# A change to a kernel

A Trainium2 kernel in Tile for eight cores. Each change is traced through the code before it is run; then its result is given, and at the end why.

## The inputs

From the reference program:

~~~python
D_MODEL = 1024
BATCH = 1
SEQ = 1024
DEPTH = 1
HEAD_DIM = 64
ROT_DIM = HEAD_DIM // 4
ROPE_THETA = 500000.0
NSA_HEADS = 8
NSA_KV_GROUPS = 2
NSA_HPG = NSA_HEADS // NSA_KV_GROUPS
CMP_BLOCK = 32
CMP_STRIDE = 16
CMP_HIDDEN = 256
SLC_BLOCK = 64
SLC_TOPK = 16
WINDOW = 512
NSA_QBLOCK = 64
FORCED_SCORE = 1e4
HGRN_HEADS = 4
HGRN_DK = 64
HGRN_DV = 64
HGRN_CHUNK = 64
MEM_HEADS = 4
MEM_TOKENS = 256
NSA_WIDTH = NSA_HEADS * HEAD_DIM
NSA_KV_WIDTH = NSA_KV_GROUPS * HEAD_DIM
HGRN_WIDTH = HGRN_HEADS * HGRN_DK
MEM_WIDTH = MEM_HEADS * HEAD_DIM
MIX_WIDTH = NSA_WIDTH + HGRN_WIDTH + MEM_WIDTH
IN_SIZES = (NSA_WIDTH, NSA_KV_WIDTH, NSA_KV_WIDTH, NSA_KV_WIDTH, NSA_KV_WIDTH, NSA_KV_WIDTH, NSA_KV_WIDTH,
            3 * NSA_HEADS, HGRN_WIDTH, HGRN_WIDTH, HGRN_WIDTH, HGRN_WIDTH, MEM_WIDTH)
IN_WIDTH = sum(IN_SIZES)
D_FF = 2816
EPS = 1e-6
MASK_VALUE = -1e30
kernel_name = "hybrid_nsa_hgrn2_memory_macaron"
~~~

The reference program's inputs, by name, type and shape, before any split over the cores:

~~~text
x: bfloat16 [1, 1024, 1024]
mem: bfloat16 [1, 256, 1024]
ffn1_norm: bfloat16 [1, 1024]
ffn1_w_gate: bfloat16 [1, 1024, 2816]
ffn1_w_up: bfloat16 [1, 1024, 2816]
ffn1_w_down: bfloat16 [1, 2816, 1024]
mix_norm: bfloat16 [1, 1024]
w_in: bfloat16 [1, 1024, 2584]
w_out: bfloat16 [1, 1024, 1024]
nsa_q_norm: bfloat16 [1, 64]
nsa_k_norm: bfloat16 [1, 64]
cmp_pos_k: bfloat16 [1, 32, 64]
cmp_w1_k: bfloat16 [1, 2048, 256]
cmp_w2_k: bfloat16 [1, 256, 64]
cmp_pos_v: bfloat16 [1, 32, 64]
cmp_w1_v: bfloat16 [1, 2048, 256]
cmp_w2_v: bfloat16 [1, 256, 64]
nsa_out_norm: bfloat16 [1, 512]
hgrn_lb_logits: bfloat16 [2, 256]
hgrn_out_norm: bfloat16 [1, 256]
mem_norm: bfloat16 [1, 1024]
mem_w_k: bfloat16 [1, 1024, 256]
mem_w_v: bfloat16 [1, 1024, 256]
mem_q_norm: bfloat16 [1, 64]
mem_k_norm: bfloat16 [1, 64]
mem_out_norm: bfloat16 [1, 256]
ffn2_norm: bfloat16 [1, 1024]
ffn2_w_gate: bfloat16 [1, 1024, 2816]
ffn2_w_up: bfloat16 [1, 1024, 2816]
ffn2_w_down: bfloat16 [1, 2816, 1024]
~~~

## The kernel

This version passes the check below. Parts that the changes do not touch are left out, as marked.

~~~python
from contextlib import ExitStack
import numpy as np
import ml_dtypes
import concourse.bass as bass
from concourse import mybir
F32 = mybir.dt.float32
F16 = mybir.dt.float16
BF16 = mybir.dt.bfloat16
U16 = mybir.dt.uint16
ACT = mybir.ActivationFunctionType
ALU = mybir.AluOpType
AX = mybir.AxisListType
D = 1024
# ... lines 14 to 18 left out
GROUPS = [list(range(8))]
C_K, C_V, PW1 = 0, 256, 516
C_T, C_S, PW2 = 0, 128, 388
# ... lines 22 to 28 left out
def _consts():
# ... lines 30 to 34 left out
    id16 = np.eye(128, dtype=np.float16)
    pos = np.arange(1024, dtype=np.float32)
# ... lines 37 to 58 left out
    for li, L in enumerate([64, 32, 16]):
# ... lines 60 to 71 left out
def _body(tc, nc, ins, outs, es):
    pid = nc.partition_id()
    C = {k: nc.inline_tensor(v, name="c_" + k) for k, v in _consts().items()}
    cp = es.enter_context(tc.sbuf_pool(name="const", bufs=1))
# ... lines 76 to 79 left out
    V, S, G, T = nc.vector, nc.scalar, nc.gpsimd, nc.tensor
    E_ = mybir.EngineType
    es.enter_context(tc.manual_schedule(engines={E_.PE, E_.Activation, E_.DVE, E_.Pool, E_.SP}))
    def bank(shape, dt=F32):
        return pb.tile(shape, dt, name="bank", tag="bank")
# ... lines 85 to 87 left out
    id16 = fix[:, 0:128].bitcast(F16)
    masks = fix[:, 128:768].bitcast(BF16)
    idb, m_own, m_far, m_ownT, m_farT = [masks[:, j * 128:(j + 1) * 128] for j in range(5)]
# ... lines 91 to 93 left out
    hgain = cp.tile([128, 4, 64], BF16, name="hgains")
# ... lines 95 to 100 left out
    ksa = op.tile([97, 2, 9, 128], F16, name="ksa")
    kwa = op.tile([97, 2, 5, 128], F16, name="kwa")
# ... lines 103 to 119 left out
    for j, nm in enumerate(["mix_norm", "ffn2_norm", "mem_norm"]):
        nc.gpsimd.dma_start(out=vecs[8 * j + 8:8 * j + 16, :], in_=ins[nm][0].rearrange("(a b) -> a b", b=128))
    for r0, n, nm in [(32, 4, "nsa_out_norm"), (36, 2, "hgrn_out_norm"), (38, 2, "mem_out_norm")]:
        nc.gpsimd.dma_start(out=vecs[r0:r0 + n, :], in_=ins[nm][0].rearrange("(a b) -> a b", b=128))
    nc.gpsimd.dma_start(out=vecs[40:44, :], in_=ins["hgrn_lb_logits"][:, :].rearrange("l (a b) -> (l a) b", b=128))
    for j, nm in enumerate(["nsa_q_norm", "nsa_k_norm", "mem_q_norm", "mem_k_norm"]):
# ... lines 126 to 130 left out
    ones = cp.tile([128, 128], F32, name="ones")
# ... lines 132 to 136 left out
        S.activation(dst, ss, ACT.Ln, bias=epsb[:dst.shape[0], 0:1], scale=1.0 / n)
        S.activation(dst, dst, ACT.Exp, scale=-0.5)
# ... lines 139 to 143 left out
        V.tensor_tensor_reduce(out=junk[:, :n], in0=src, in1=src, scale=1.0, scalar=0.0, op0=ALU.mult, op1=ALU.add, accum_out=dst)
# ... lines 145 to 164 left out
    FT = [(0, 128), (128, 128), (256, 96)]
    aT1 = ep.tile([128, 3, 8, 128], F16, name="aT1")
    def up_mm(hf, fi):
        sl = slice(4 * hf, 4 * hf + 4)
        f0, fw = FT[fi]
# ... lines 170 to 174 left out
    def up_act(hf, fi, pg, pu):
        sl = slice(4 * hf, 4 * hf + 4)
        f0, fw = FT[fi]
# ... lines 178 to 199 left out
    def chunk():
        return wp.tile([128, 8, 512], BF16, name="wchunk", tag="wchunk")
# ... lines 202 to 217 left out
    w1, w2, pos = {}, {}, {}
    for a in "kv":
# ... lines 220 to 223 left out
        pos[a] = cp.tile([16, 128], BF16, name="pos" + a)
        nc.sync.dma_start(out=pos[a][:], in_=ins["cmp_pos_" + a][0].rearrange("(k l) d -> k (l d)", l=2))
    w_ig = win_tile(1816, 512)
# ... lines 227 to 235 left out
    qA = op.tile([97, 8, 128], F16, name="qA")
# ... lines 237 to 243 left out
    def scaled_T(src, r, mul, gcol, dst, ks, evac=("V", "A")):
        dg = a2.tile([128, 128], F16, name="dg")
        V.tensor_scalar(dg[:], id16, r, mul, ALU.mult, ALU.mult)
        plain_T(src, dg[:], gcol, dst, ks, evac)
    def plain_T(src, dg, gcol, dst, ks, evac=("V", "A")):
        ks = list(ks)
        for i in range(0, len(ks), 4):
            kk = ks[i:i + 4]
            n = len(kk)
            pt = bank([128, 4, 128])
            for j, k in enumerate(kk):
                T.matmul(pt[:, j, :], src[:, k * 128:(k + 1) * 128], dg, start=True, stop=True)
            if evac[(i // 4) % len(evac)] == "V":
                V.tensor_tensor(dst[:, kk[0]:kk[0] + n, :], pt[:, :n, :], gains[:, gcol + kk[0]:gcol + kk[0] + n].unsqueeze(2).to_broadcast([128, n, 128]), ALU.mult)
            else:
                for j, k in enumerate(kk):
                    S.activation(dst[:, k, :], pt[:, j, :], ACT.Copy, scale=gains[:, gcol + k:gcol + k + 1])
    def proj(wt, w, hT):
        ps = bank([128, 512])
        for k in range(8):
            T.matmul(ps[:, :w], hT[:, k, :], wt[:, k, :w], start=k == 0, stop=k == 7)
        return ps
    def rope_to(dst, src, nh):
        t = a2.tile([128, 2, 8, 16], F32, name="ropet")
        bc = lambda a: a.unsqueeze(1).to_broadcast([128, nh, a.shape[1]])
        V.tensor_tensor(t[:, 0, :nh, :], src[:, :, 0:16], bc(rope[:, 0:16]), ALU.mult)
        V.tensor_tensor(t[:, 1, :nh, 0:8], src[:, :, 8:16], bc(rope[:, 16:24]), ALU.mult)
        V.tensor_tensor(t[:, 1, :nh, 8:16], src[:, :, 0:8], bc(rope[:, 24:32]), ALU.mult)
        V.tensor_tensor(dst[:, :, 0:16], t[:, 0, :nh, :], t[:, 1, :nh, :], ALU.add)
    def head_sq(srcs):
        sq = a2.tile([128, 8, 64], F32, name="sq")
        n = 0
        for s_ in srcs:
            m = s_.shape[1]
            S.activation(sq[:, n:n + m, :], s_, ACT.Square)
            n += m
        return sq[:, :n, :]
    def head_fin(sq):
        n = sq.shape[1]
        ss = a2.tile([128, 8], F32, name="hss", bufs=4)
        V.tensor_reduce(ss[:, :n], sq, AX.X, ALU.add)
        rstd_of(ss[:, :n], ss[:, :n], 64)
        return ss[:, :n]
    def hg(j, n):
        return hgain[:, j:j + 1, :].to_broadcast([128, n, 64])
    def bch(r, n):
        return r.unsqueeze(2).to_broadcast([128, n, 64])
    def sigmoid(dst, src):
        S.activation(dst, src, ACT.Relu, bias=c80[:, 0:1])
        S.activation(dst, dst, ACT.Exp, bias=c80[:, 0:1], scale=-1.0)
        S.activation(dst, dst, ACT.Ln, bias=one1[:, 0:1])
        S.activation(dst, dst, ACT.Exp, scale=-1.0)
# ... lines 296 to 304 left out
    def evac(dst, src):
# ... lines 306 to 310 left out
    def down(c0, w):
        pt = piece(part, c0, w)
        m = 512 // w
        for t in range(0, 8, m):
            po = bank([128, m, w])
# ... lines 316 to 320 left out
        with tc.collective(replica_groups=GROUPS, shared_outs=[rc], sems=1) as cc:
            (recv,) = cc.sems
            inc = cc.remote_dma_broadcast_einops(rc, pt, remote_sem=recv, rearrange="R p S f -> S p R f")
            cc.wait_inc(recv, inc, acquire=[rc])
# ... lines 325 to 339 left out
    for t in range(2):
        scaled_T(memx[:, t, :], ssm[:, t:t + 1], 1.0, 24, memh[:, :, t * 128:(t + 1) * 128], range(8))
    down(*PIECES[1])
    down(*PIECES[2])
    def mem_mm(t):
        pk = bank([128, 2, 4, 64])
        for c, wt in enumerate((w_mk, w_mv)):
# ... lines 347 to 349 left out
    def mem_post(t, pk):
        sq = head_sq([pk[:, 0]])
        S.copy(vm[:, t, :, 0:64], pk[:, 1])
        kmf = a2.tile([128, 4, 64], F32, name="kmf")
        V.tensor_tensor(kmf[:], pk[:, 0], hg(3, 4), ALU.mult)
        rm = head_fin(sq)
        kmn = a2.tile([128, 4, 64], F16, name="kmn")
        V.tensor_tensor(kmn[:], kmf[:], bch(rm, 4), ALU.mult)
        return kmn
    def mem_T(t, kmn):
        ptm = bank([64, 4, 128], F16)
        for h in range(4):
            T.transpose(ptm[:, h, :], kmn[:, h, :], id16)
        S.copy(kmT[:, :, t * 128:(t + 1) * 128], ptm[:])
    lbt = op.tile([128, 4], F32, name="lbt")
# ... lines 365 to 370 stand in the diff
    pk1 = mem_mm(1)
    x1_piece(1, *PIECES[1])
    x1_piece(2, *PIECES[2])
    es1.close()
    ap = es.enter_context(tc.sbuf_pool(name="act", bufs=1, reuse_waits="tile"))
    def sum_rstd(ss, n, d):
        r = a2.tile([128, 1], F32, name="r1")
        V.tensor_reduce(r[:], ss[:, 0:n], AX.X, ALU.add)
        rstd_of(r[:], r[:], d)
        return r
    hT = ap.tile([128, 8, 128], F16, name="hT", tag="hT")
    r1 = sum_rstd(ss1, 3, D)
    mem_T(0, kmn0)
    scaled_T(x1s, r1[:, 0:1], 1.0 / ASC, 8, hT, range(8))
    pay1r = ap.tile([128, PW1], U16, name="pay1")
    pay1 = pay1r[:].bitcast(F16)
    ev1r = ap.tile([128, 12, PW1], U16, name="every1")
    every1 = ev1r[:].bitcast(F16)
    vpay = pay1[:, C_V:C_V + 260].rearrange("p (j d) -> p j d", d=65)
    G.memset(vpay[:, :, 64:65], 1.0)
    G.memset(ev1r[:, 0:4, :], 0)
    ps_kv = proj(w_kv, 512, hT)
# ... lines 393 to 395 left out
    sqk = a2.tile([128, 8, 64], F32, name="sq")
    S.activation(sqk[:, 0:2, :], kv3[:, 4:6, :], ACT.Square)
    V.tensor_tensor(kn[:, :, 0, :], kv3[:, 4:6, :], hg(1, 2), ALU.mult)
    ps_kw = proj(w_kw, 280, hT)
    kw3 = ps_kw[:, 0:256].rearrange("p (h d) -> p h d", d=64)
    krc = ap.tile([128, 4, 64], F16, name="krc")
    rope_to(krc[:, 0:2, :], kv3[:, 0:2, :], 2)
    S.activation(sqk[:, 2:4, :], kw3[:, 0:2, :], ACT.Square)
    V.tensor_tensor(kn[:, :, 1, :], kw3[:, 0:2, :], hg(1, 2), ALU.mult)
    psqf = bank([128, 4, 128])
    for j in range(4):
        for k in range(8):
            T.matmul(psqf[:, j, :], w_qf[:, k, j * 128:(j + 1) * 128], hT[:, k, :], start=k == 0, stop=k == 7)
    rk = head_fin(sqk[:, 0:4, :]).rearrange("p (b g) -> p g b", b=2)
    S.copy(vpay[:, 0:2, 0:64], kv3[:, 6:8, :])
    S.copy(vpay[:, 2:4, 0:64], kw3[:, 2:4, :])
    S.copy(krc[:, 0:2, 16:64], kv3[:, 0:2, 16:64])
    S.copy(krc[:, 2:4, :], kv3[:, 2:4, :])
    knf = kn[:].rearrange("p g b d -> p (g b) d")
    rope_to(knf, knf, 4)
    kr = ap.tile([128, 2, 2, 64], F16, name="kr")
    V.tensor_tensor(kr[:], kn[:], rk.unsqueeze(3).to_broadcast([128, 2, 2, 64]), ALU.mult)
# ... lines 418 to 423 stand in the diff
    V.tensor_copy(kpay, ptk[:])
    with tc.collective(replica_groups=GROUPS, shared_outs=[ev1r[:, 4:12, :]], sems=1) as cc:
# ... lines 426 to 478 stand in the diff
    for ai, a in enumerate("kv"):
        for ht in range(2):
            for ab in range(2):
# ... lines 482 to 558 stand in the diff
    ob = ap.tile([128, 8, 64], F32, name="ob")
    mixh = ap.tile([128, D], F16, name="mixh")
    ssy = ap.tile([128, 2], F32, name="ssy")
    ssn = ap.tile([128, 2], F32, name="ssn")
    mT = ap.tile([128, 8, 128], F16, name="mT")
    def bc4(m):
        return m.unsqueeze(1).to_broadcast([128, 4, 128])
    def masked4(mask, lhs, rhs):
        ps = bank([128, 4, 128])
        T.matmul(ps[:], idb, bc4(mask), start=True, stop=True)
# ... lines 569 to 571 left out
    def mx_own(g):
        ps = masked4(m_own, lambda j: qA[:, g * 4 + j, :], lambda j: ksa[:, g, 0, :])
        V.tensor_reduce(mxs[:, g * 4:g * 4 + 4, 0], ps[:], AX.X, ALU.max)
    def mx_sel(g, j, c):
        h = g * 4 + j
        ps = bank([128, 512])
        T.matmul(ps[:], qA[:, h, :], ksa[:, g, 1 + 4 * c:5 + 4 * c, :], start=True, stop=True)
        V.tensor_reduce(mxs[:, h, 1 + c:2 + c], ps[:], AX.X, ALU.max)
    def mx_far(g):
        ps = masked4(m_far, lambda j: qA[:, g * 4 + j, :], lambda j: kwa[:, g, 4, :])
        V.tensor_reduce(mxw[:, g * 4:g * 4 + 4, 0], ps[:], AX.X, ALU.max)
    def mx_win(g, j):
        h = g * 4 + j
        ps = bank([128, 4, 128])
        T.matmul(ps[:], qA[:, h, :], kwa[:, g, 0:4, :], start=True, stop=True)
        T.matmul(ps[:, 0, :], idb, m_own, start=False, stop=True, skip_group_check=True)
        V.tensor_reduce(mxw[:, h, 1:2], ps[:].rearrange("p a b -> p (a b)"), AX.X, ALU.max)
    def mx_fin(g, br):
        qt, mx = ((qS, mxs), (qW, mxw))[br]
        nm = a2.tile([128, 4], F32, name="nm")
# ... lines 592 to 597 stand in the diff
        S.copy(qt[64:68, g * 4:g * 4 + 4, :], pn[64:68])
    def vsl(g, j):
        if j == 0:
            return vpay[:, g, :]
        return every1[:, 3 + j, C_V + g * 65:C_V + g * 65 + 65]
    def vwn(g, j):
        if j == 0:
            return vpay[:, 2 + g, :]
        return vwin[:, j if j < 4 else 0, g, :]
    def p_score(g, br, j):
        qt, kt = ((qS, ksa), (qW, kwa))[br]
        ps = bank([128, 4, 128])
        mask = m_ownT if j == 0 else (m_farT if (br == 1 and j == 4) else None)
        if mask is not None:
            T.matmul(ps[:], idb, bc4(mask), start=True, stop=False)
        T.matmul(ps[:], kt[:, g, j, :], qt[:, g * 4:g * 4 + 4, :], start=mask is None, stop=True)
        P = a2.tile([128, 4, 128], F16, name="P", bufs=4)
        S.activation(P[:], ps[:], ACT.Exp)
        return P
    def p_val(po, g, br, j, P):
        if j == 0:
            T.matmul(po[:].rearrange("p a b -> p (a b)"), id16, zer[:, 0:260], start=True, stop=True, skip_group_check=True)
        vf = (vsl, vwn)[br]
        nt = (9, 5)[br]
        for h in range(4):
            T.matmul(po[:, h, :], P[:, h, :], vf(g, j), start=False, stop=j == nt - 1, skip_group_check=True)
    def p_fin(po, g, br, last):
        ls = a2.tile([128, 4], F32, name="ls")
        V.reciprocal(ls[:], po[:, :, 64])
        V.tensor_tensor(facs[:, 1 + br, g * 4:g * 4 + 4], ls[:], gates[:, g * 4:g * 4 + 4, 1 + br], ALU.mult)
        ot = a2.tile([128, 4, 64], F32, name="ot")
        V.tensor_tensor(ot[:], po[:, :, 0:64], facs[:, 1 + br, g * 4:g * 4 + 4].unsqueeze(2).to_broadcast([128, 4, 64]), ALU.mult)
        if last:
            dst = mixh[:, g * 256:g * 256 + 256]
            V.tensor_tensor(dst.rearrange("p (h d) -> p h d", d=64), ob[:, g * 4:g * 4 + 4, :], ot[:], ALU.add)
# ... lines 633 to 645 stand in the diff
    def mem_q2(qmn):
        ptm = bank([64, 4, 128], F16)
        for h in range(4):
            T.transpose(ptm[:, h, :], qmn[:, h, :], id16)
        qmT = ap.tile([64, 4, 128], F16, name="qmT")
        S.copy(qmT[:], ptm[:])
        return qmT
    nmm = ap.tile([128, 4], F32, name="nmm")
    pm = ap.tile([128, 4, 256], F16, name="pm")
    def mem_s(hp, qmT):
        psm = bank([128, 2, 256])
        for j in range(2):
            T.matmul(psm[:, j, :], qmT[:, hp * 2 + j, :], kmT[:, hp * 2 + j, :], start=True, stop=True)
# ... lines 659 to 670 stand in the diff
                T.matmul(pom[:, h, :], pmT[:, h * 2 + t, :], vm[:, t, h, :], start=t == 0, stop=t == 1)
        return pom
    def mem_fin(pom):
        rl = ap.tile([128, 4], F32, name="rlm")
        V.reciprocal(rl[:], pom[:, :, 64])
        V.tensor_tensor(mixh[:, 768:1024].rearrange("p (a b) -> p a b", b=64), pom[:, :, 0:64], bch(rl[:], 4), ALU.mult)
        sumsq(ssy[:, 1:2], mixh[:, 768:1024], 256)
        rstd_of(ssy[:, 1:2], ssy[:, 1:2], 256)
    AT = ap.tile([128, 4, 128], BF16, name="AT")
    ATv = AT[:].rearrange("s (p h) t -> s p h t", h=2)
    def hg_z():
        E03 = E[:, 0:3, :]
        V.scalar_tensor_tensor(E03, E03, -1.0, E03, ALU.mult, ALU.min)
        S.activation(E[:, 0:5, :], E[:, 0:5, :], ACT.Exp)
        for li, L in enumerate([64, 32, 16]):
            for half, src in ((0, k2), (1, q2)):
                vw = lambda a: a.rearrange("p (n h l) -> p n h l", h=2, l=L)[:, :, half, :]
                G.tensor_tensor(vw(Z[:, li, :]), vw(E[:, li, :]), vw(src), ALU.mult)
        G.tensor_tensor(Z[:, 3, :], E[:, 3, :], q2, ALU.mult)
        G.tensor_tensor(Z[:, 4, :], E[:, 4, :], k2, ALU.mult)
        G.tensor_tensor(Z[:, 5, :], Ex[:, 0, :], q2, ALU.mult)
    def hg_intra(hh):
        r = slice(hh * 64, hh * 64 + 64)
        pA = bank([128, 2, 128])
        T.matmul(pA[:].rearrange("a b c -> a (b c)"), id16, zer[:, 0:256], start=True, stop=True)
        for p in range(2):
            for li, L in enumerate([64, 32, 16]):
                for n in range(64 // L):
                    s0 = 2 * L * n
# ... lines 700 to 711 left out
    smk = ap.tile([128, 7, 128], F32, name="smk", tag="s4", bufs=1)
    def hg_state():
        decm = ap.tile([128, 8, 2], F32, name="decm")
        G.tensor_tensor(decm[:], sev[:, :, 128:130], svt[:, 0:8].unsqueeze(2).to_broadcast([128, 8, 2]), ALU.mult)
        G.tensor_tensor(decm[:], decm[:], svt[:, 8:16].unsqueeze(2).to_broadcast([128, 8, 2]), ALU.add)
        G.memset(wsuf[:, 6, :], 1.0)
        for r in range(5, -1, -1):
            G.tensor_tensor(wsuf[:, r, :], wsuf[:, r + 1, :], decm[:, r + 1, :], ALU.mult)
        G.tensor_tensor(wsuf[:, 0:7, :], wsuf[:, 0:7, :], svt[:, 0:7].unsqueeze(2).to_broadcast([128, 7, 2]), ALU.mult)
        for p in range(2):
            G.tensor_tensor(smk[:, :, p * 64:p * 64 + 64], sev[:, 0:7, p * 64:p * 64 + 64], wsuf[:, 0:7, p:p + 1].to_broadcast([128, 7, 64]), ALU.mult)
    def hg_state2():
        st = ap.tile([128, 128], F32, name="st")
        V.tensor_reduce(st[:], smk[:].rearrange("p r k -> p k r"), AX.X, ALU.add)
        V.tensor_copy(stb[:].rearrange("p a b -> p (a b)"), st[:])
    oh = ap.tile([128, 4, 64], F32, name="oh", tag="s2", bufs=6)
    def hg_out1():
        poh = bank([128, 4, 64])
        for hd in range(4):
            T.matmul(poh[:, hd, :], AT[:, hd, :], vh[:, hd, :], start=True, stop=True)
        ohi = ap.tile([128, 4, 64], F32, name="ohi", tag="s2", bufs=6)
        pois = []
        for hh in range(2):
            poi = bank([128, 2, 64])
            r = slice(hh * 64, hh * 64 + 64)
            for p in range(2):
                T.matmul(poi[:, p, :], Z[r, 5, p * 128:(p + 1) * 128], stb[r, p, :], start=True, stop=True)
            pois.append(poi)
        for hh in range(2):
            S.copy(ohi[:].rearrange("t (p h) v -> t p h v", h=2)[:, :, hh, :], pois[hh][:])
# ... lines 742 to 748 stand in the diff
    hid16 = ap.tile([128, 2, 4, 64], F16, name="hid16")
    sgh = ap.tile([128, 2, 4, 64], F32, name="sgh", tag="s2", bufs=6)
    def cmp_hid():
        eT = ev2[:, :, C_T:C_T + 128].rearrange("p r (h b j n) -> p r h b j n", h=2, b=2, j=4)
        for ht in range(2):
            hv = hid[:, ht].rearrange("p j (r n) -> p j r n", n=8)
            ea = eT[:, :, ht, 0].rearrange("p r j n -> p j r n")
            eb = eT[:, :, ht, 1].rearrange("p r j n -> p j r n")
            G.tensor_tensor(hv[:, :, :, 0:7], ea[:, :, :, 0:7], eb[:, :, :, 1:8], ALU.add)
            G.tensor_tensor(hv[:, :, 0:7, 7], ea[:, :, 0:7, 7], eb[:, :, 1:8, 0], ALU.add)
            G.tensor_copy(hv[:, :, 7, 7], ea[:, :, 7, 7])
    def cmp_sig():
        sigmoid(sgh[:], hid[:])
        V.tensor_tensor(hid16[:], hid[:], sgh[:], ALU.mult)
    vc = ap.tile([64, 2, 64], F16, name="vc")
    kcT = ap.tile([64, 2, 64], F16, name="kcT")
    def cmp_kv():
        pc = bank([64, 4, 64])
        for j in range(4):
            a = "kv"[j // 2]
            for ht in range(2):
                T.matmul(pc[:, j, :], hid16[:, ht, j, :], w2[a][:, ht, :], start=ht == 0, stop=ht == 1)
        sqc = ap.tile([64, 2, 64], F32, name="sqc", tag="s2", bufs=6)
        S.activation(sqc[:], pc[:, 0:2, :], ACT.Square)
# ... lines 773 to 781 stand in the diff
        ptkc = bank([64, 2, 64], F16)
        for g in range(2):
            T.transpose(ptkc[:, g, :], kcn[:, g, :], id16[0:64, 0:64])
        S.copy(kcT[:], ptkc[:])
    pcs = ap.tile([128, 8, 64], F32, name="pcs", tag="s2", bufs=6)
    pc16 = ap.tile([128, 8, 64], F16, name="pc16")
    lc = ap.tile([128, 8], F32, name="lc")
    def cmp_s():
        psc = bank([128, 8, 64])
        T.matmul(psc[:], idb, cmk[:, 0:64].unsqueeze(1).to_broadcast([128, 8, 64]), start=True, stop=True)
        for h in range(8):
            T.matmul(psc[:, h, :], qA[0:64, h, :], kcT[:, h // 4, :], start=False, stop=True, skip_group_check=True)
        mc = ap.tile([128, 8], F32, name="mc")
        V.tensor_reduce(mc[:], psc[:], AX.X, ALU.max)
        V.tensor_tensor(pcs[:], psc[:], bch(mc[:], 8), ALU.subtract)
# ... lines 797 to 889 stand in the diff
        for i, k in enumerate((6, 7, 4, 5)):
            T.matmul(po[c][:], mT[:, k, :], w_o[c][:, k, :], start=i == 0, stop=False)
    scaled_T(mixh, rn[:, 0:1], 1.0, 32, mT, range(4), evac=("V",))
    x2 = ap.tile([128, D], F32, name="x2", tag="s4")
    x2s = ap.tile([128, D], F16, name="x2s", tag="Z")
    ss2 = ap.tile([128, 2], F32, name="ss2")
    for c in range(2):
        cs = slice(c * 512, c * 512 + 512)
        for k in range(4):
            T.matmul(po[c][:], mT[:, k, :], w_o[c][:, k, :], start=False, stop=k == 3)
        V.tensor_tensor(x2[:, cs], po[c][:], x1[:, cs], ALU.add)
        sumsq(ss2[:, c:c + 1], x2[:, cs], 512)
        V.tensor_scalar(x2s[:, cs], x2[:, cs], ASC, None, ALU.mult)
    hT2 = ap.tile([128, 8, 128], F16, name="hT", tag="hT")
    r2 = sum_rstd(ss2, 2, D)
    scaled_T(x2s, r2[:, 0:1], 1.0 / ASC, 16, hT2, range(8))
    aT2 = ap.tile([128, 22, 128], F16, name="aT2", tag="E")
    ft = 0
    for n, tg, tu in up2:
# ... lines 909 to 917 left out
    for pi, (c0, w) in enumerate([(0, 256), (256, 256), (512, 256), (768, 128), (896, 128)]):
        po = bank([128, 512])
# ... lines 920 to 924 left out
        with tc.collective(replica_groups=GROUPS, shared_outs=[ya], sems=1) as cc:
            (recv,) = cc.sems
            inc = cc.remote_dma_broadcast_einops(ya, yb[:], remote_sem=recv, repeat="R p f -> S p R f")
            cc.wait_inc(recv, inc, acquire=[ya])
# ... lines 929 to 931 left out
~~~

## The check

Each version is built for the chip and then run in the instruction-level simulator with its race detector on. The run must end, and the outputs must be finite and agree with the reference within bounds. A version can fail by a data race, a semaphore race, a deadlock, NaN or inf, wrong values, a read of memory that it has not written, or a refusal by the build. The simulator fills memory that was never written with NaN and refuses most reads of bytes that still belong to an earlier tile. Tile gives a tile its slot at its first write; tiles of one tag take their slots in the order in which the code first writes them, while other ready work may be reordered; a deadlock over slots is found when the kernel is built.

## Change 1, to the kernel above

~~~diff
--- before.py
+++ after.py
@@ -365,6 +365,11 @@
     V.tensor_tensor(lbt[:, 0:2], gains[:, 40:42], gains[:, 42:44], ALU.subtract)
     sigmoid(lbt[:, 0:2], lbt[:, 0:2])
     V.tensor_scalar(lbt[:, 2:4], lbt[:, 0:2], -1.0, 1.0, ALU.mult, ALU.add)
+    ppos = bank([128, 2, 16])
+    for ai, a in enumerate("kv"):
+        T.matmul(ppos[:, ai, :], pos[a][:], idb[:16, :16], start=True, stop=True)
+    posT = op.tile([128, 2, 16], F32, name="posT")
+    S.copy(posT[:], ppos[:])
     pk0 = mem_mm(0)
     kmn0 = mem_post(0, pk0)
     x1_piece(0, *PIECES[0])
@@ -418,6 +423,9 @@
     ptk = bank([128, 2, 128], F16)
     for g in range(2):
         T.transpose(ptk[:, g, :], kr[:, g].rearrange("p b d -> p (b d)"), id16)
+    ptc = bank([64, 4, 128], F16)
+    for j in range(4):
+        T.transpose(ptc[:, j, :], krc[:, j, :], id16)
     ps_qa = proj(w_qa, 512, hT)
     qa3 = ps_qa[:].rearrange("p (h d) -> p h d", d=64)
     kpay = pay1[:, C_K:C_K + 256].rearrange("p (g t) -> p g t", g=2)
@@ -426,53 +434,27 @@
         (recv,) = cc.sems
         inc = cc.remote_dma_broadcast_einops(ev1r[:, 4:12, :], pay1r[:], remote_sem=recv, repeat="R p f -> S p R f")
         cc.wait_inc(recv, inc, acquire=[ev1r[:, 4:12, :]])
+    kcab = ap.tile([128, 2, 4, 64], F16, name="kcab")
+    pev = ptc[:].rearrange("p j (n l two) -> p j n l two", l=8, two=2)
+    for ab in range(2):
+        for ai in range(2):
+            for e in range(2):
+                r = slice(64 * e, 64 * e + 64)
+                V.tensor_tensor(kcab[r, ab, 2 * ai:2 * ai + 2, :].rearrange("p j (n l) -> p j n l", l=8),
+                                pev[:, 2 * ai:2 * ai + 2, :, :, e],
+                                posT[r, ai, ab * 8:ab * 8 + 8].unsqueeze(1).unsqueeze(1).to_broadcast([64, 2, 8, 8]), ALU.add)
     V.tensor_copy(ksa[0:64, :, 0, :], kpay[0:64])
     V.tensor_copy(kwa[0:64, :, 0, :], kpay[64:128])
     sgf = ap.tile([128, 4, 128], F32, name="sgf", tag="s2", bufs=6)
     S.activation(sgf[:], psqf[:], ACT.Relu, bias=c80[:, 0:1])
     S.activation(sgf[:], sgf[:], ACT.Exp, bias=c80[:, 0:1], scale=-1.0)
+    sqq = head_sq([qa3])
     S.activation(sgf[:], sgf[:], ACT.Ln, bias=one1[:, 0:1])
-    sqq = head_sq([qa3])
-    S.activation(sgf[:], sgf[:], ACT.Exp, scale=-1.0)
+    gates = ap.tile([128, 8, 3], F32, name="gates")
+    gf = gates[:].rearrange("p h c -> p (h c)")
+    S.copy(gf, ps_kw[:, 256:280])
     qn = ap.tile([128, 8, 64], F32, name="qn", tag="s2", bufs=6)
     V.tensor_tensor(qn[:], qa3, hg(0, 8), ALU.mult)
-    ptc = bank([64, 4, 128], F16)
-    for j in range(4):
-        T.transpose(ptc[:, j, :], krc[:, j, :], id16)
-    ppos = bank([128, 2, 16])
-    for ai, a in enumerate("kv"):
-        T.matmul(ppos[:, ai, :], pos[a][:], idb[:16, :16], start=True, stop=True)
-    rq = head_fin(sqq)
-    rope_to(qn[:], qn[:], 8)
-    ps_ig = proj(w_ig, 512, hT)
-    qr = ap.tile([128, 8, 64], F16, name="qr")
-    V.tensor_tensor(qr[:], qn[:], bch(rq, 8), ALU.mult)
-    posT = ap.tile([128, 2, 16], F16, name="posT")
-    kce = ap.tile([128, 4, 64], F16, name="kce")
-    pev = ptc[:].rearrange("p j (t two) -> p j t two", two=2)
-    S.copy(posT[:], ppos[:])
-    S.copy(kce[0:64], pev[:, :, :, 0])
-    S.copy(kce[64:128], pev[:, :, :, 1])
-    ptq = bank([64, 8, 128], F16)
-    for h in range(8):
-        T.transpose(ptq[:, h, :], qr[:, h, :], id16)
-    kcab = ap.tile([128, 2, 4, 64], F16, name="kcab")
-    for ab in range(2):
-        for ai in range(2):
-            G.tensor_tensor(kcab[:, ab, 2 * ai:2 * ai + 2, :].rearrange("p j (n l) -> p j n l", l=8),
-                            kce[:, 2 * ai:2 * ai + 2, :].rearrange("p j (n l) -> p j n l", l=8),
-                            posT[:, ai, ab * 8:ab * 8 + 8].unsqueeze(1).unsqueeze(1).to_broadcast([128, 2, 8, 8]), ALU.add)
-    fg = ap.tile([128, 2, 128], F32, name="fg")
-    for p in range(2):
-        V.tensor_scalar(fg[:, p, :], sgf[:, 2 + p, :], lbt[:, 2 + p:3 + p], lbt[:, p:p + 1], ALU.mult, ALU.add)
-    lf = ap.tile([128, 2, 128], F32, name="lf")
-    S.activation(lf[:], fg[:], ACT.Ln)
-    S.copy(qA[0:64, 0:4, :], ptq[:, 0:4, :])
-    kh = ap.tile([128, 2, 128], F32, name="kh")
-    V.tensor_scalar(kh[:], fg[:], -1.0, 1.0, ALU.mult, ALU.add)
-    V.tensor_copy(qA[0:64, 4:8, :], ptq[:, 4:8, :])
-    vh = ap.tile([128, 4, 64], F16, name="vh")
-    S.copy(vh[:], ps_ig[:, 0:256].rearrange("p (h d) -> p h d", d=64))
     pay2r = ap.tile([128, PW2], U16, name="pay2")
     pay2 = pay2r[:].bitcast(F16)
     psT = bank([128, 2, 2, 4, 8])
@@ -482,77 +464,15 @@
                 for lp in range(8):
                     T.matmul(psT[:, ht, ab, 2 * ai:2 * ai + 2, :], w1[a][:, ab * 8 + lp, ht * 128:(ht + 1) * 128],
                              kcab[:, ab, 2 * ai:2 * ai + 2, lp::8], start=lp == 0, stop=lp == 7)
-    E = ap.tile([128, 7, 256], F32, name="E", tag="E")
-    for p in range(2):
-        V.tensor_tensor_scan(E[:, 5, p * 128:(p + 1) * 128], ones[:], lf[:, p, :], 0.0, ALU.mult, ALU.add)
-    b = E[:, 5, :]
-    bv = b.rearrange("p (n l) -> p n l", l=128)
-    V.tensor_tensor(E[:, 6, :].rearrange("p (n l) -> p n l", l=128), bv[:, :, 127:128].to_broadcast([128, 2, 128]), bv, ALU.subtract)
-    Ex = ap.tile([128, 2, 256], F32, name="Ex", tag="s2", bufs=6)
-    S.activation(Ex[:], E[:, 5:7, :], ACT.Exp)
-    qh = ap.tile([128, 2, 128], F32, name="qh")
-    V.scalar_tensor_tensor(qh[:], sgf[:, 0:2, :], 0.125, psqf[:, 0:2, :], ALU.mult, ALU.mult)
-    Z = ap.tile([128, 7, 256], BF16, name="Z", tag="Z")
-    q2 = qh[:].rearrange("p a t -> p (a t)")
-    k2 = kh[:].rearrange("p a t -> p (a t)")
-    for li, L in enumerate([64, 32, 16]):
-        bv = b.rearrange("p (n l) -> p n l", l=2 * L)
-        G.tensor_tensor(E[:, li, :].rearrange("p (n l) -> p n l", l=2 * L), bv,
-                        bv[:, :, L - 1:L].to_broadcast([128, 128 // L, 2 * L]), ALU.subtract)
-    bv = b.rearrange("p (n l) -> p n l", l=16)
-    V.tensor_tensor(Z[:, 6, :], Ex[:, 1, :], k2, ALU.mult)
-    V.tensor_tensor(E[:, 3, :].rearrange("p (n l) -> p n l", l=16), bv, bv[:, :, 7:8].to_broadcast([128, 16, 16]), ALU.subtract)
-    V.tensor_scalar(E[:, 4, :], E[:, 3, :], -1.0, None, ALU.mult)
-    pke = bank([128, 2, 128], BF16)
-    for p in range(2):
-        T.transpose(pke[:, p, :], Z[:, 6, p * 128:(p + 1) * 128], idb)
-    keT = ap.tile([128, 2, 128], BF16, name="keT")
-    S.copy(keT[:], pke[:])
-    S.copy(pay2[:, C_T:C_T + 128], psT[:].rearrange("p a b c d -> p (a b c d)"))
-    pst = bank([128, 2, 64])
-    for hd in range(4):
-        p, hh = hd // 2, hd % 2
-        T.matmul(pst[hh * 64:hh * 64 + 64, p, :], keT[:, p, hh * 64:hh * 64 + 64], vh[:, hd, :], start=True, stop=True)
-    stp = pay2[:, C_S:C_S + 260].bitcast(F32)
-    S.copy(stp[:, 128:130], Ex[:, 0, :].rearrange("p (a t) -> p a t", a=2)[:, :, 127])
-    S.copy(stp[:, 0:128], pst[:].rearrange("p a b -> p (a b)"))
-    ev2r = ap.tile([128, 8, PW2], U16, name="every2")
-    ev2 = ev2r[:].bitcast(F16)
-    with tc.collective(replica_groups=GROUPS, shared_outs=[ev2r[:]], sems=1) as cc:
-        (recv,) = cc.sems
-        inc = cc.remote_dma_broadcast_einops(ev2r[:], pay2r[:], remote_sem=recv, repeat="R p f -> S p R f")
-        cc.wait_inc(recv, inc, acquire=[ev2r[:]])
-    gh = ap.tile([128, 256], F32, name="gh")
-    gates = ap.tile([128, 8, 3], F32, name="gates")
-    gf = gates[:].rearrange("p h c -> p (h c)")
-    S.copy(gh[:], ps_ig[:, 256:512])
-    sgg = ap.tile([128, 256], F32, name="sgg", tag="s2", bufs=6)
-    gate = cp.tile([1, 8], U16, name="gate")
-    nc.sync.dma_start(out=gate[:], in_=ev2r[0:1, 7, 0:8])
-    w_o = []
-    for c in range(2):
-        t = chunk()
-        nc.sync.dma_start(out=t[:], in_=ins["w_out"][0][:, c * 512:(c + 1) * 512].rearrange("(k p) f -> p k f", p=128))
-        w_o.append(t)
-    up2 = []
-    f0 = 0
-    for n in (4, 4, 4, 4, 4, 2):
-        w = n * 128
-        pair = []
-        for nm in ("gate", "up"):
-            t = chunk()
-            nc.sync.dma_start(out=t[:, :, :w], in_=ins["ffn2_w_" + nm][0][:, f0:f0 + w].rearrange("(k p) f -> p k f", p=128))
-            pair.append(t)
-        up2.append((n, pair[0], pair[1]))
-        f0 += w
-    dn2 = []
-    for c in range(2):
-        dn2.append([])
-        for f in (0, 8, 16):
-            n = min(8, 22 - f)
-            t = chunk()
-            nc.sync.dma_start(out=t[:, :n, :], in_=ins["ffn2_w_down"][0][f * 128:(f + n) * 128, c * 512:(c + 1) * 512].rearrange("(k p) d -> p k d", p=128))
-            dn2[c].append(t)
+    rq = head_fin(sqq)
+    S.activation(sgf[:], sgf[:], ACT.Exp, scale=-1.0)
+    rope_to(qn[:], qn[:], 8)
+    qr = ap.tile([128, 8, 64], F16, name="qr")
+    V.tensor_tensor(qr[:], qn[:], bch(rq, 8), ALU.mult)
+    ptq = bank([64, 8, 128], F16)
+    for h in range(8):
+        T.transpose(ptq[:, h, :], qr[:, h, :], id16)
+    ps_ig = proj(w_ig, 512, hT)
     mxs = ap.tile([128, 8, 3], F32, name="mxs")
     mxw = ap.tile([128, 8, 2], F32, name="mxw")
     facs = ap.tile([128, 3, 8], F32, name="facs")
@@ -592,6 +512,9 @@
         V.tensor_reduce(nm[:], mx[:, g * 4:g * 4 + 4, :], AX.X, ALU.max, negate=True)
         nmz = a2.tile([128, 4, 4], F16, name="nmz")
         V.tensor_tensor(nmz[:], nm[:].unsqueeze(2).to_broadcast([128, 4, 4]), d16, ALU.mult)
+        return qt, nmz
+    def mx_fin2(g, f):
+        qt, nmz = f
         pn = bank([128, 4, 128])
         for h in range(4):
             T.matmul(pn[64:68, h, :], nmz[:, h, :], id16, start=True, stop=True)
@@ -633,13 +556,111 @@
             sumsq(ssn[:, g:g + 1], dst, 256)
         else:
             V.tensor_tensor(ob[:, g * 4:g * 4 + 4, :], ob[:, g * 4:g * 4 + 4, :], ot[:], ALU.add)
+    evk = every1[:, 4:12, C_K:C_K + 256].rearrange("p r (g t) -> p g r t", g=2)
+    wsl = every1[:, bass.ds(pid, 4), :]
+    wk = wsl[64:128, :, C_K:C_K + 256].rearrange("p r (g t) -> p g r t", g=2)
+    vwin = ap.tile([128, 4, 2, 65], F16, name="vwin")
+    def gather_w(g):
+        G.tensor_copy(kwa[0:64, g, 1:4, :], wk[:, g, 1:4, :])
+        G.tensor_copy(kwa[0:64, g, 4, :], wk[:, g, 0, :])
+    fg = ap.tile([128, 2, 128], F32, name="fg")
+    for p in range(2):
+        V.tensor_scalar(fg[:, p, :], sgf[:, 2 + p, :], lbt[:, 2 + p:3 + p], lbt[:, p:p + 1], ALU.mult, ALU.add)
+    lf = ap.tile([128, 2, 128], F32, name="lf")
+    S.activation(lf[:], fg[:], ACT.Ln)
+    S.copy(qA[0:64, 0:4, :], ptq[:, 0:4, :])
+    kh = ap.tile([128, 2, 128], F32, name="kh")
+    V.tensor_scalar(kh[:], fg[:], -1.0, 1.0, ALU.mult, ALU.add)
+    V.tensor_copy(qA[0:64, 4:8, :], ptq[:, 4:8, :])
+    gather_w(0)
+    E = ap.tile([128, 7, 256], F32, name="E", tag="E")
+    for p in range(2):
+        V.tensor_tensor_scan(E[:, 5, p * 128:(p + 1) * 128], ones[:], lf[:, p, :], 0.0, ALU.mult, ALU.add)
+    b = E[:, 5, :]
+    bv = b.rearrange("p (n l) -> p n l", l=128)
+    V.tensor_tensor(E[:, 6, :].rearrange("p (n l) -> p n l", l=128), bv[:, :, 127:128].to_broadcast([128, 2, 128]), bv, ALU.subtract)
+    Ex = ap.tile([128, 2, 256], F32, name="Ex", tag="s2", bufs=6)
+    S.activation(Ex[:], E[:, 5:7, :], ACT.Exp)
+    vh = ap.tile([128, 4, 64], F16, name="vh")
+    S.copy(vh[:], ps_ig[:, 0:256].rearrange("p (h d) -> p h d", d=64))
+    V.tensor_copy(ksa[0:64, 0, 1:9, :], evk[0:64, 0])
+    mx_own(0)
+    Z = ap.tile([128, 7, 256], BF16, name="Z", tag="Z")
+    qh = ap.tile([128, 2, 128], F32, name="qh")
+    q2 = qh[:].rearrange("p a t -> p (a t)")
+    k2 = kh[:].rearrange("p a t -> p (a t)")
+    for li, L in enumerate([64, 32, 16]):
+        bv = b.rearrange("p (n l) -> p n l", l=2 * L)
+        G.tensor_tensor(E[:, li, :].rearrange("p (n l) -> p n l", l=2 * L), bv,
+                        bv[:, :, L - 1:L].to_broadcast([128, 128 // L, 2 * L]), ALU.subtract)
+    V.tensor_tensor(Z[:, 6, :], Ex[:, 1, :], k2, ALU.mult)
+    mx_sel(0, 0, 0)
+    pke = bank([128, 2, 128], BF16)
+    for p in range(2):
+        T.transpose(pke[:, p, :], Z[:, 6, p * 128:(p + 1) * 128], idb)
+    keT = ap.tile([128, 2, 128], BF16, name="keT")
+    S.copy(keT[:], pke[:])
+    S.copy(pay2[:, C_T:C_T + 128], psT[:].rearrange("p a b c d -> p (a b c d)"))
+    bv = b.rearrange("p (n l) -> p n l", l=16)
+    V.scalar_tensor_tensor(qh[:], sgf[:, 0:2, :], 0.125, psqf[:, 0:2, :], ALU.mult, ALU.mult)
+    V.tensor_tensor(E[:, 3, :].rearrange("p (n l) -> p n l", l=16), bv, bv[:, :, 7:8].to_broadcast([128, 16, 16]), ALU.subtract)
+    V.tensor_scalar(E[:, 4, :], E[:, 3, :], -1.0, None, ALU.mult)
+    mx_sel(0, 0, 1)
+    mx_sel(0, 1, 0)
+    pst = bank([128, 2, 64])
+    for hd in range(4):
+        p, hh = hd // 2, hd % 2
+        T.matmul(pst[hh * 64:hh * 64 + 64, p, :], keT[:, p, hh * 64:hh * 64 + 64], vh[:, hd, :], start=True, stop=True)
+    stp = pay2[:, C_S:C_S + 260].bitcast(F32)
+    S.copy(stp[:, 128:130], Ex[:, 0, :].rearrange("p (a t) -> p a t", a=2)[:, :, 127])
+    S.copy(stp[:, 0:128], pst[:].rearrange("p a b -> p (a b)"))
+    ev2r = ap.tile([128, 8, PW2], U16, name="every2")
+    ev2 = ev2r[:].bitcast(F16)
+    with tc.collective(replica_groups=GROUPS, shared_outs=[ev2r[:]], sems=1) as cc:
+        (recv,) = cc.sems
+        inc = cc.remote_dma_broadcast_einops(ev2r[:], pay2r[:], remote_sem=recv, repeat="R p f -> S p R f")
+        cc.wait_inc(recv, inc, acquire=[ev2r[:]])
+    gh = ap.tile([128, 256], F32, name="gh")
+    S.copy(gh[:], ps_ig[:, 256:512])
+    sgg = ap.tile([128, 256], F32, name="sgg", tag="s2", bufs=6)
+    gate = cp.tile([1, 8], U16, name="gate")
+    nc.sync.dma_start(out=gate[:], in_=ev2r[0:1, 7, 0:8])
+    w_o = []
+    for c in range(2):
+        t = chunk()
+        nc.sync.dma_start(out=t[:], in_=ins["w_out"][0][:, c * 512:(c + 1) * 512].rearrange("(k p) f -> p k f", p=128))
+        w_o.append(t)
+    up2 = []
+    f0 = 0
+    for n in (4, 4, 4, 4, 4, 2):
+        w = n * 128
+        pair = []
+        for nm in ("gate", "up"):
+            t = chunk()
+            nc.sync.dma_start(out=t[:, :, :w], in_=ins["ffn2_w_" + nm][0][:, f0:f0 + w].rearrange("(k p) f -> p k f", p=128))
+            pair.append(t)
+        up2.append((n, pair[0], pair[1]))
+        f0 += w
+    dn2 = []
+    for c in range(2):
+        dn2.append([])
+        for f in (0, 8, 16):
+            n = min(8, 22 - f)
+            t = chunk()
+            nc.sync.dma_start(out=t[:, :n, :], in_=ins["ffn2_w_down"][0][f * 128:(f + n) * 128, c * 512:(c + 1) * 512].rearrange("(k p) d -> p k d", p=128))
+            dn2[c].append(t)
     def mem_q1():
         ps_qm = proj(w_qm, 256, hT)
         qm3 = ps_qm[:, 0:256].rearrange("p (h d) -> p h d", d=64)
         sq = head_sq([qm3])
         qmf = a2.tile([128, 4, 64], F32, name="kmf")
         V.tensor_tensor(qmf[:], qm3, hg(2, 4), ALU.mult)
-        rm = head_fin(sq)
+        return sq, qmf
+    def mem_q1b(f):
+        sq, qmf = f
+        return head_fin(sq), qmf
+    def mem_q1c(f):
+        rm, qmf = f
         qmn = ap.tile([128, 4, 64], F16, name="qmn")
         V.tensor_tensor(qmn[:], qmf[:], bch(rm, 4), ALU.mult)
         return qmn
@@ -659,12 +680,14 @@
         V.tensor_reduce(nmm[:, hp * 2:hp * 2 + 2], psm[:], AX.X, ALU.max, negate=True)
         for j in range(2):
             S.activation(pm[:, hp * 2 + j, :], psm[:, j, :], ACT.Exp, bias=nmm[:, hp * 2 + j:hp * 2 + j + 1])
-    def mem_pv():
+    def mem_pT():
         pmT = ap.tile([128, 8, 128], F16, name="pmT", tag="pmT")
         ptp = bank([128, 8, 128], F16)
         for j in range(8):
             T.transpose(ptp[:, j, :], pm[:, j // 2, (j % 2) * 128:(j % 2) * 128 + 128], id16)
         S.copy(pmT[:], ptp[:])
+        return pmT
+    def mem_pv(pmT):
         pom = bank([128, 4, 65])
         for h in range(4):
             for t in range(2):
@@ -742,7 +765,8 @@
         V.tensor_tensor(oh[:], poh[:], ohi[:], ALU.add)
         return head_sq([oh[:]])
     def hg_out2(sq):
-        rh = head_fin(sq)
+        return head_fin(sq)
+    def hg_out3(rh):
         V.tensor_tensor(oh[:], oh[:], bch(rh, 4), ALU.mult)
         V.tensor_tensor(mixh[:, 512:768], oh[:].rearrange("p a b -> p (a b)"), gh[:], ALU.mult)
     hid = ap.tile([128, 2, 4, 64], F32, name="hid", tag="s2", bufs=6)
@@ -773,9 +797,12 @@
         S.copy(vc[:], pc[:, 2:4, :])
         ssc = ap.tile([64, 2], F32, name="ssc")
         V.tensor_reduce(ssc[:], sqc[:], AX.X, ALU.add)
+        V.tensor_tensor(sqc[:], pc[:, 0:2, :], hgain[0:64, 1:2, :].to_broadcast([64, 2, 64]), ALU.mult)
         rstd_of(ssc[:], ssc[:], 64)
+        return sqc, ssc
+    def cmp_kv2(f):
+        sqc, ssc = f
         kcn = ap.tile([64, 2, 64], F16, name="kcn")
-        V.tensor_tensor(sqc[:], pc[:, 0:2, :], hgain[0:64, 1:2, :].to_broadcast([64, 2, 64]), ALU.mult)
         V.tensor_tensor(kcn[:], sqc[:], ssc[:].unsqueeze(2).to_broadcast([64, 2, 64]), ALU.mult)
         return kcn
     def cmp_kT(kcn):
@@ -797,93 +824,149 @@
         S.activation(pcs[:], pcs[:], ACT.Exp)
     def cmp_p():
         V.tensor_tensor(pc16[:], pcs[:], cmk[:, 64:128].unsqueeze(1).to_broadcast([128, 8, 64]), ALU.mult)
+        V.tensor_reduce(lc[:], pc16[:], AX.X, ALU.add)
+        V.tensor_scalar(lc[:], lc[:], 1e-30, None, ALU.max)
+        V.reciprocal(lc[:], lc[:])
+        V.tensor_tensor(facs[:, 0, :], lc[:], gates[:, :, 0], ALU.mult)
+    def cmp_pT():
         ptpc = bank([64, 8, 128], F16)
         for h in range(8):
             T.transpose(ptpc[:, h, :], pc16[:, h, :], id16)
-        V.tensor_reduce(lc[:], pc16[:], AX.X, ALU.add)
         pcT = ap.tile([64, 8, 128], F16, name="pcT", tag="pmT")
         V.tensor_copy(pcT[:], ptpc[:])
-        V.tensor_scalar(lc[:], lc[:], 1e-30, None, ALU.max)
-        V.reciprocal(lc[:], lc[:])
-        V.tensor_tensor(facs[:, 0, :], lc[:], gates[:, :, 0], ALU.mult)
+        return pcT
+    def cmp_o(pcT):
         poc = bank([128, 8, 64])
         for h in range(8):
             T.matmul(poc[:, h, :], pcT[:, h, :], vc[:, h // 4, :], start=True, stop=True)
         V.tensor_tensor(ob[:], poc[:], bch(facs[:, 0, :], 8), ALU.mult)
-    evk = every1[:, 4:12, C_K:C_K + 256].rearrange("p r (g t) -> p g r t", g=2)
-    wsl = every1[:, bass.ds(pid, 4), :]
-    wk = wsl[64:128, :, C_K:C_K + 256].rearrange("p r (g t) -> p g r t", g=2)
-    vwin = ap.tile([128, 4, 2, 65], F16, name="vwin")
-    def gather_w(g):
-        G.tensor_copy(kwa[0:64, g, 1:4, :], wk[:, g, 1:4, :])
-        G.tensor_copy(kwa[0:64, g, 4, :], wk[:, g, 0, :])
-    mx_own(0)
-    V.tensor_copy(ksa[0:64, 0, 1:9, :], evk[0:64, 0])
-    gather_w(0)
-    mx_sel(0, 0, 0)
+    box = {}
+    def B(k, f, *a):
+        box[k] = f(*[box[x] for x in a])
+    units = [(0, 0, j) for j in range(9)] + [(0, 1, j) for j in range(5)] + [(1, 0, j) for j in range(9)] + [(1, 1, j) for j in range(5)]
+    todo, queue = list(units), []
+    def pv_pop():
+        g, br, j, P = queue.pop(0)
+        if j == 0:
+            box["po"] = bank([128, 4, 65])
+        p_val(box["po"], g, br, j, P)
+        if j == (9, 5)[br] - 1:
+            fins.append((box["po"], g, br))
+    fins = []
+    def P_():
+        if todo:
+            g, br, j = todo.pop(0)
+            queue.append((g, br, j, p_score(g, br, j)))
+        if len(queue) > 2 or not todo:
+            pv_pop()
+    def F_():
+        po, g, br = fins.pop(0)
+        p_fin(po, g, br, br == 1)
     hg_z()
-    mx_sel(0, 0, 1)
-    qmn = mem_q1()
+    sigmoid(gf, gf)
+    sigmoid(sgg[:], gh[:])
+    mx_sel(0, 1, 1)
+    B("q1", mem_q1)
+    mx_sel(0, 2, 0)
+    B("q2", mem_q1b, "q1")
+    mx_sel(0, 2, 1)
     mem_T(1, kmn1)
-    mx_sel(0, 1, 0)
-    mx_sel(0, 1, 1)
-    qmT = mem_q2(qmn)
-    sigmoid(gf, ps_kw[:, 256:280])
-    mx_sel(0, 2, 0)
-    mx_sel(0, 2, 1)
-    mem_s(0, qmT)
     mx_sel(0, 3, 0)
+    B("q3", mem_q1c, "q2")
     mx_sel(0, 3, 1)
-    mx_fin(0, 0)
-    mem_s(1, qmT)
+    B("f00", lambda: mx_fin(0, 0))
     V.tensor_copy(qS[0:64], qA[0:64])
     mx_far(0)
+    B("qmT", mem_q2, "q3")
     mx_win(0, 0)
-    pom = mem_pv()
+    mx_fin2(0, box["f00"])
     mx_win(0, 1)
+    mem_s(0, box["qmT"])
+    P_()
     mx_win(0, 2)
+    mem_s(1, box["qmT"])
     cmp_hid()
+    G.tensor_tensor(gh[:], gh[:], sgg[:], ALU.mult)
     gather_w(1)
     G.tensor_copy(vwin[:].rearrange("p r g d -> p r (g d)"), wsl[:, :, C_V + 130:C_V + 260])
     hg_state()
+    P_()
     mx_win(0, 3)
-    mx_fin(0, 1)
     V.tensor_copy(qW[0:64], qA[0:64])
+    B("f01", lambda: mx_fin(0, 1))
+    P_()
     V.tensor_copy(ksa[0:64, 1, 1:9, :], evk[0:64, 1])
-    units = [(0, 0, j) for j in range(9)] + [(0, 1, j) for j in range(5)] + [(1, 0, j) for j in range(9)] + [(1, 1, j) for j in range(5)]
-    state = {"q": [], "po": None}
-    def pv_pop():
-        g, br, j, P = state["q"].pop(0)
-        if j == 0:
-            state["po"] = bank([128, 4, 65])
-        p_val(state["po"], g, br, j, P)
-        if j == (9, 5)[br] - 1:
-            p_fin(state["po"], g, br, br == 1)
-    box = {}
-    def gate_h():
-        sigmoid(sgg[:], gh[:])
-        G.tensor_tensor(gh[:], gh[:], sgg[:], ALU.mult)
-    seq = [lambda: mx_own(1), lambda: mx_sel(1, 0, 0), lambda: mx_sel(1, 0, 1), lambda: cmp_sig(), lambda: mx_sel(1, 1, 0),
-           lambda: mx_sel(1, 1, 1), lambda: mx_sel(1, 2, 0),
-           lambda: box.update(kcn=cmp_kv()), lambda: mx_sel(1, 2, 1), lambda: mx_sel(1, 3, 0),
-           lambda: cmp_kT(box["kcn"]), lambda: mx_sel(1, 3, 1), lambda: mx_fin(1, 0), lambda: cmp_s(),
-           lambda: mx_far(1), lambda: mx_win(1, 0), lambda: cmp_p(), lambda: mx_win(1, 1), lambda: mx_win(1, 2), lambda: mx_win(1, 3),
-           lambda: mx_fin(1, 1), lambda: mem_fin(pom), lambda: hg_intra(0), lambda: hg_intra(1), lambda: hg_state2(),
-           lambda: gate_h(),
-           lambda: box.update(sq=hg_out1()), lambda: hg_out2(box["sq"]),
-           lambda: scaled_T(mixh, ssy[:, 1:2], 1.0, 32, mT, (6, 7)), lambda: plain_T(mixh, id16, 32, mT, (4, 5), evac=("V",))]
-    per = [2, 2, 2, 2, 2, 2, 2, 2, 1, 1, 1, 1, 1, 1] + [1] * 14
-    for i, (g, br, j) in enumerate(units):
-        P = p_score(g, br, j)
-        state["q"].append((g, br, j, P))
-        for _ in range(per[i]):
-            if seq:
-                seq.pop(0)()
-        if len(state["q"]) > 1:
-            pv_pop()
-    while seq:
-        seq.pop(0)()
-    pv_pop()
+    mx_own(1)
+    B("pmT", mem_pT)
+    P_()
+    mx_sel(1, 0, 0)
+    mx_fin2(0, box["f01"])
+    P_()
+    mx_sel(1, 0, 1)
+    B("pom", mem_pv, "pmT")
+    cmp_sig()
+    P_()
+    mx_sel(1, 1, 0)
+    P_()
+    mx_sel(1, 1, 1)
+    B("c1", cmp_kv)
+    P_()
+    mx_sel(1, 2, 0)
+    mem_fin(box["pom"])
+    P_()
+    mx_sel(1, 2, 1)
+    B("c2", cmp_kv2, "c1")
+    P_()
+    mx_sel(1, 3, 0)
+    cmp_kT(box["c2"])
+    P_()
+    mx_sel(1, 3, 1)
+    B("f10", lambda: mx_fin(1, 0))
+    P_()
+    mx_far(1)
+    cmp_s()
+    P_()
+    mx_win(1, 0)
+    mx_fin2(1, box["f10"])
+    P_()
+    mx_win(1, 1)
+    P_()
+    cmp_p()
+    mx_win(1, 2)
+    P_()
+    mx_win(1, 3)
+    B("f11", lambda: mx_fin(1, 1))
+    B("pcT", cmp_pT)
+    P_()
+    hg_intra(0)
+    P_()
+    cmp_o(box["pcT"])
+    F_()
+    P_()
+    mx_fin2(1, box["f11"])
+    P_()
+    F_()
+    hg_intra(1)
+    P_()
+    hg_state2()
+    P_()
+    scaled_T(mixh, ssy[:, 1:2], 1.0, 32, mT, (6, 7))
+    P_()
+    B("h1", hg_out1)
+    P_()
+    P_()
+    B("h2", hg_out2, "h1")
+    P_()
+    P_()
+    hg_out3(box["h2"])
+    P_()
+    P_()
+    plain_T(mixh, id16, 32, mT, (4, 5), evac=("V",))
+    while todo or queue or fins:
+        if todo or queue:
+            P_()
+        if fins:
+            F_()
     rn = sum_rstd(ssn, 2, 512)
     po = [bank([128, 512]) for _ in range(2)]
     for c in range(2):
~~~

### Trace

1. Hunks in order.
 - Hunk 1: `ppos` (one bank) and `posT` move ahead of `pk0`; `posT` goes from `ap` F16 to `op` F32.
 - Hunk 2: `ptc` moves before `ps_qa`.
 - Hunk 3: `kce` and the Pool `kcab` adds become eight VectorE adds out of PSUM; `gf` is copied out of `ps_kw` early.
 - Hunk 4: the E/Z/state/`ev2r` block moves below the `mx_*` definitions; `rq`, `qr`, `ptq`, `ps_ig` now follow `psT`.
 - Hunks 5-6: `mx_fin` splits in two; `gather_w(0)`, the `ksa` gather, `mx_own(0)` and three `mx_sel` are interleaved; `mem_q1` splits in three.
 - Hunks 7-9: `mem_pv`, `hg_out2` and `cmp_kv` split.
 - Hunk 10: `cmp_p` splits, and the unit loop is written out with `P_`, `F_`, `queue`, `fins`. Tags touched include bank, s2, pmT, sq, hss, kmf, nmz, P.

2. `posT`: are its sources ready so early? `pos[a]` gets its `nc.sync.dma_start` above, and `idb` is in `masks`. `S.copy(posT[:], ppos[:])` writes all 128 partitions × 2 × 16 before `kcab`. Both matmul operands are BF16, as in the old place. Closed.

3. `kcab`: are the values the same? Old: kce[e half, j, t] = ptc[:, j, 2t+e], t = n*8+l, plus posT[ai, ab*8+l]. New: `pev` splits 128 as n=8, l=8, two=2, so `pev[:, 2*ai:2*ai+2, :, :, e]` is element 16n+2l+e = 2(8n+l)+e, the same. Trips: ab=0, ai=0, e=0 writes partitions 0-63, j 0-1; ab=0, ai=1, e=1 writes 64-127, j 2-3; the last, ab=1, ai=1, e=1, writes 64-127 of slab 1. All eight pieces are covered before `psT` reads.

4. Is that operand mix legal? For e=1, in0 is PSUM partitions 0-63, in1 is SBUF 64-127, and the output starts at 64. The Trainium skill's VectorE page limits an instruction to one tensor input from PSUM, met here, and its start-partition comparison covers SBUF inputs, of which there is one. Free dims number three per operand (steps 128, 16, 2 for in0). An F16 PSUM read is allowed at its element size. The same page's hang clause needs two SBUF tensor inputs, so these adds are no A. No line refuses it; some risk is left in a builder check that is not shown.

5. Banks. Does moving `qh` below `mx_sel(0, 0, 0)` deadlock? `psqf` is read by `qh` on V after that reduce. Under strict rotation over eight banks, ps_kv, ps_kw, psqf, ptk, ptc, ps_qa, psT, ptq, ps_ig, mx_own would make mx_sel(0,0,0) the eleventh and put it on `psqf`'s bank, with `qh` behind its reduce: a cycle. Is the rotation strict? In the earlier version `ps_kw` was held until `sigmoid(gf, ps_kw[...])`, far beyond eight later banks, and `po` spans nine units. Slots come from a free pool, so what counts is the number live.

6. Live count at `mx_sel(0, 0, 0)`: psqf, psT (until the `pay2` copy), ps_ig (until `gh`), mx_own, itself; ptk, ptc, ps_qa, ps_kv, ps_kw and ptq have all readers earlier in each engine's order. With `pke` and the next `mx_sel`, about seven. The `pb` depth is left out, but PSUM allows eight. The earlier hold of `ps_kw` is gone, which lowers pressure. No cycle on printed lines.

7. Engine order round that block. PE: psT, ptq, ps_ig, mx_own, mx_sel, pke. V: kcab before qr, scan, E6, the `ksa` gather, mx_own reduce, Z6, mx_sel reduce. ACT: lf, qA copy, Ex, vh, keT. `pke` needs Z6, which sits before the mx_sel(0,0,0) reduce; Ex needs E6, earlier on V. Pool: `gather_w(0)` waits on the first broadcast, sent earlier by every core, so the second send cannot hold it up. Closed.

8. `mx_own(0)` reads qA rows 0-63: `S.copy(qA[0:64, 0:4...` and the V copy of 4:8 precede it. `mx_sel(0, ...)` reads ksa blocks 1-8, copied one line before `mx_own(0)`. `mx_far(0)` has `gather_w(0)`. Rows 64-96 are set in left-out lines.

9. s2 (six slots), in first-write order: sgf, qn, Ex, sgg, hid, sgh, sqc, pcs, ohi, oh. The last four need four free slots: sgf is last read by `qh`, much earlier; qn is dead after `qr`; Ex is dead after `hg_z`; sgg is dead after the `gh` multiply. All are behind the writer.

10. Other tags: `sq` from mem_q1 to mem_q1b crosses only a mx_sel; qmf crosses mem_T(1), which allocates no kmf; hg_out1 to hg_out2 crosses two P_. nmz from each mx_fin to its mx_fin2 crosses no other nmz. pmT: mem_pv reads before cmp_pT writes pcT. `P` has four buffers against three queued.

11. Does the hand-written `P_`/`F_` schedule respect its data? P_ number n scores unit n-1; from the third it pops unit n-3. P_1 (unit 0) follows mx_fin2(0, f00) and the qS copy. P_10 (unit 9, branch 1) follows mx_fin2(0, f01), which stands before P_5. P_11 pops unit 8, filling fins. P_15 (unit 14) follows mx_fin2(1, f10) just after P_13. P_16 pops unit 13, the second fin. First `F_` comes after P_18 and `cmp_o`, so `ob` is written; the second after P_20. P_24 (unit 23) follows mx_fin2(1, f11), before P_20. P_25 pops unit 22. P_28 scores unit 27, P_29 pops 26, and the closing loop pops 27 and runs F_ for (1,0), then (1,1). `fins` is never empty at an F_.

12. Maxima: mx_fin(0,0) follows all eight mx_sel(0); f01 follows mx_far and four mx_win; f10 and f11 likewise for g=1. vwin and `gather_w(1)` come before P_2, and the first vwin read is unit 10's value matmul.

13. Gates: `S.copy(gf, ps_kw...)` then `sigmoid(gf, gf)`, in place element by element on ACT, before `cmp_p` reads gates. `gh` is multiplied by sgg on Pool after the sigmoid, and read in hg_out3. sgf's final Exp precedes `fg`. `cmp_kv` overwrites sqc after its reduce, on the same tile, with a tracked dependency. mixh 512:768 is written in hg_out3 before `plain_T`; 768:1024 and ssy before `scaled_T(..., (6, 7))`.

14. Weighing: no fault was found. The riskiest new access is the e=1 add with PSUM partitions 0-63 against `posT[64:128]`; it is closed by `posT` being the only SBUF input and by the complete `posT` write. Next comes bank pressure, closed by the live count. The forecast is a pass, with a build refusal or slot deadlock as the remaining risk.

Verdict before the run: it passes the check (chance of passing: 82 in 100).

### Result

The version passed the check.

## Why change 1 passed

A near version read memory that it had not written, or went out of bounds:

~~~text
concourse.bass_interp.WorkerFailure: Worker process crashed during simulation: 1 (exit code 1), 2 (exit code 1), 3 (exit code 1), 4 (exit code 1), 5 (exit code 1), 6 (exit code 1), 7 (exit code 1), 8 (exit code 1)
Worker 1 raised RuntimeError: Attempt to read data for sbuf tensor ssn_1019 (id: 111) accessed memory that's potentially conflicting with
- rcv_493 (line 300, id: 64)
(The other workers' errors are in this exception's `raised`, and on stderr.)
~~~

From that version to this one:

~~~diff
--- before.py
+++ after.py
@@ -963,6 +963,7 @@
     P_()
     plain_T(mixh, id16, 32, mT, (4, 5), evac=("V",))
-    while todo or queue:
-        P_()
+    while todo or queue or fins:
+        if todo or queue:
+            P_()
         if fins:
             F_()
~~~

The easiest place to break was the hand-written drain, and it holds. `P_()` stands 29 times between `hg_z()` and the last `plain_T`. Call n scores unit n-1; calls 3 to 28 each pop unit n-3, and call 29, with `todo` empty, pops unit 26. Unit 22, the end of (1, 0), is popped at call 25. Both explicit `F_()` calls were spent on (0, 0) and (0, 1).

The tail therefore starts with unit 27 in `queue` and (1, 0) in `fins`. Its first trip pops unit 27, which adds (1, 1), and finishes (1, 0). The test `while todo or queue or fins:` gives a second trip, which skips `P_()` and finishes (1, 1).

In the near version `while todo or queue:` ends after that first trip. `p_fin` for (1, 1) is never issued, so its `sumsq(ssn[:, g:g + 1], dst, 256)` never writes column 1, and its add into `dst` never writes `mixh` 256:512. `sum_rstd(ssn, 2, 512)` then reads both columns. The message names `ssn_1019` reading bytes conflicting with the earlier tile `rcv_493`, which fits; that column 1 is the unwritten part comes from the code. The rule, that most reads of bytes still belonging to an earlier tile are refused, is the check's.

On a chip. No chip run of this version is shown, and a pass in the simulator leaves that open.

The trace in hindsight. Step 11 decided it: "the closing loop pops 27 and runs F_ for (1,0), then (1,1)" recounts correctly. Step 14 ranks the `e=1` add as riskiest and leaves the drain unnamed, though step 11 had closed it.

Step 4 is false in one place: "VectorE page limits an instruction to one tensor input from PSUM". The PSUM page states that limit; the add obeys it either way.

Steps 5 and 6 rest on the left-out `pb` depth and an inferred free pool, step 8 partly on left-out rows. The result settles that the build accepted the PSUM adds and found no slot deadlock.

To carry over. When a loop that finished accumulators inline becomes a hand-placed schedule with a deferred list, count pushes against pops to the end and check that the tail empties that list too, since a skipped finish leaves its output columns unwritten.
